# A change to a kernel

A Trainium2 kernel in raw Bass. Each change is traced through the code before it is run; then its result is given, and at the end why.

## The inputs

From the reference program:

~~~python
D_MODEL = 1024
BATCH = 1
SEQ = 512
DEPTH = 1
GRID_W = 64
CTX_LEN = 256
D_A = D_MODEL
HEAD_A = 64
H_A = D_A // HEAD_A
R_W = 64
R_A = 64
R_G = 128
SHIFT_W = 3
GN_EPS = 64e-5
D_B = D_MODEL
CHUNK = 128
G_B = 8
C_B = D_B // G_B
N_EXP = 16
CAP_FACTOR = 2
D_FF = 2 * D_MODEL
N_RWKV = 3 * D_A + 2 * R_W + 2 * R_A + R_G
N_IN = N_RWKV + 2 * D_B + 2 * D_MODEL
ALPHA = (2 * DEPTH) ** 0.25
BETA = (8 * DEPTH) ** -0.25
LN_EPS = 1e-5
_first_inputs = first_inputs
_narrow_inputs = first_inputs
DEPTH_2 = 2
N_EVEN = (DEPTH_2 + 1) // 2
N_ODD = DEPTH_2 // 2
EPS = 1e-6
DA_HEADS = 4
DA_HEAD_DIM = 64
DA_WIDTH = DA_HEADS * 2 * DA_HEAD_DIM
Q_BLOCK = 128
T5_BUCKETS = 32
T5_MAX_DIST = 128
LRU_WIDTH = D_MODEL // 2
LRU_BLOCKS = 8
LRU_BLOCK = LRU_WIDTH // LRU_BLOCKS
CONV_W = 4
CONV_PAD = (2, 1)
LRU_C = 8.0
EVEN_IN = 4 * DA_WIDTH + 2 * LRU_WIDTH
EVEN_MIX = DA_WIDTH + LRU_WIDTH
NA_HEADS = 16
NA_HEAD_DIM = 64
NA_WIDTH = NA_HEADS * NA_HEAD_DIM
NA_WIN_R = 8
NA_WIN_C = 16
def setup_inputs(seed=0):
    out = dict(first_inputs(seed))
    for name, value in second_inputs(seed + 1).items():
        if name != "x":
            out[name + "_2"] = value
    return out
def setup_inputs(seed=0):
    import zlib
    import numpy as np
    out = dict(_drawn_inputs(seed))
    spreads = {}
    factors = {'ada_b_2': 6.959,
     'norm_g_2': 8.0,
     'final_g_2': 8.519,
     't5_table_2': 8.0,
     'da_lam_2': 8.0,
     'da_subln_g_2': 8.0,
     'lru_conv_b_2': 8.0,
     'lru_w_a_2': 3.358,
     'lru_b_a_2': 47.69,
     'lru_b_x_2': 8.0,
     'na_rpb_2': 8.0}
    for name, (base, spread) in spreads.items():
        noise = np.random.default_rng([zlib.crc32(name.encode()), seed]).standard_normal(out[name].shape)
        drawn = base * np.exp(spread * noise) if base else spread * noise
        out[name] = __import__('jax').numpy.asarray(drawn.astype(out[name].dtype))
    for name, factor in factors.items():
        out[name] = (out[name] * factor).astype(out[name].dtype)
    return out
~~~

## The kernel

This version passes the check below. Parts that the changes do not touch are left out, as marked.

~~~python
from contextlib import ExitStack
import concourse.bass as bass
import numpy as np
from concourse import mybir
F32 = mybir.dt.float32
ALU = mybir.AluOpType
ACT = mybir.ActivationFunctionType
AX = mybir.AxisListType
P = 128
T, TC, D = 512, 256, 1024
TA = T + TC
KT = D // P
NX, NC_ = T // P, TC // P
NT = NX + NC_
HEAD = 64
# ... lines 16 to 20 left out
class Steps:
    def __init__(self, eng, sem, base=0):
        self.eng, self.sem, self.base, self.n = eng, sem, base, 0
    def then(self, ins):
        self.n += 1
        return ins.then_inc(self.sem, 1)
    def settle(self):
        self.eng.wait_ge(self.sem, self.base + self.n)
    def last(self, ins):
        self.then(ins)
        self.settle()
# ... lines 32 to 34 left out
        self.bank = [stack.enter_context(nc.psum_tensor(f"bank{i}", [P, 512], F32)) for i in range(8)]
# ... lines 36 to 47 left out
    def sb(self, name, shape, stack=None):
        return (stack or self.stack).enter_context(self.nc.sbuf_tensor(name, shape, F32))
# ... lines 50 to 57 left out
class Conditioning:
    W = 512
# ... lines 60 to 63 left out
        self.row = k.sb(name + "_row", [P, 2, self.W], s)
# ... lines 65 to 98 left out
        per = self.W // P
# ... lines 100 to 103 left out
class WeighedSums:
    W, SUMS = 512, 4
    def __init__(self, k, s, chunks, bank, loose):
        self.k, self.chunks = k, chunks
        per = self.W // P
        self.out = bank[:, 0:per * len(chunks)]
        self.w = k.sb("ws_w", [P, 2, KT // 2, self.W], s)
        self.sums = loose.rearrange("p (a n) -> p a n", a=self.SUMS)
# ... lines 112 to 115 left out
    def load(self, sp, i):
        w, c, _ = self.chunks[i]
        rows = w.rearrange("(p h j) n -> p h j n", h=2, j=KT // 2)
        for h in range(2):
            if i:
                sp.wait_ge(self.half_read[h], i)
            sp.dma_start(self.w[:, h], rows[:, h, :, c:c + self.W]).then_inc(self.half_in[h], 16)
    def weigh(self, dve, i):
        own = self.own = self.own or Steps(dve, self.steps)
        _, _, which = self.chunks[i]
# ... lines 126 to 145 left out
        per = self.W // P
# ... lines 147 to 152 left out
    def add_bias(self, dve, chunks, at, bias):
        per, which = self.W // P, self.chunks[chunks[0]][2]
# ... lines 155 to 158 left out
def stage_modulated_norm(k, hT, w_low, low_loaded, masks):
# ... lines 160 to 162 left out
    S = {n: k.sem("n1_" + n) for n in names}
    own_d, own_p = k.sem("n1_dve"), k.sem("n1_pool")
    with ExitStack() as s, nc.Block() as block:
# ... lines 166 to 189 left out
        sc = k.sb("sc", [P, KT, 3], s)
# ... lines 191 to 193 left out
        def _(sp):
# ... lines 195 to 199 left out
            for dst, src in small:
                sp.dma_start(dst, src).then_inc(S["rows_in"], 16)
# ... lines 202 to 206 left out
        def _(pool):
# ... lines 208 to 219 left out
            make_scan_masks(pool, Steps(pool, k.sem("mask_steps")), masks)
        @block.scalar
        def _(act):
# ... lines 223 to 252 left out
            for j in range(KT):
                act.activation(hT[:, j, T:TA], hT[:, j, T:TA], ACT.Identity, scale=sc[:, j, 1:2], bias=k.mod[:, j, 1:2]).then_inc(S["moved_c"], 1)
                if j in X_BY_ACT:
                    act.activation(hT[:, j, 0:T], hT[:, j, 0:T], ACT.Identity, scale=sc[:, j, 0:1], bias=k.mod[:, j, 0:1]).then_inc(S["moved_x"], 1)
        @block.vector
        def _(dve):
# ... lines 259 to 266 left out
            own.then(dve.scalar_tensor_tensor(masks["center"][:], k.head_ones[:], -1.0 / HEAD, k.ident[:], ALU.mult, ALU.add))
# ... lines 268 to 300 left out
            for j in range(KT):
                if j not in X_BY_ACT:
                    dve.tensor_scalar(hT[:, j, 0:T], hT[:, j, 0:T], sc[:, j, 0:1], k.mod[:, j, 0:1], ALU.mult, ALU.add).then_inc(S["moved_x"], 1)
# ... lines 304 to 332 left out
def shifted(own, dve, parts, w):
    for dst, z, n in parts:
        own.then(dve.tensor_scalar(dst, z, w[1], None, ALU.mult))
    own.settle()
    for dst, z, n in parts:
        own.then(dve.scalar_tensor_tensor(dst[:, 1:n], z[:, 0:n - 1], w[0], dst[:, 1:n], ALU.mult, ALU.add))
    own.settle()
    for dst, z, n in parts:
        own.then(dve.scalar_tensor_tensor(dst[:, 0:n - 1], z[:, 1:n], w[2], dst[:, 0:n - 1], ALU.mult, ALU.add))
    own.settle()
# ... lines 343 to 347 left out
def scan_masks(k, s):
    return dict(
# ... lines 350 to 353 left out
        center=k.sb("m_center", [P, P], s),
# ... lines 355 to 368 left out
    def keep(view, base, pattern, mult, fill=0.0, op=ALU.is_ge):
        return own.then(pool.affine_select(out=view, in_=view, compare_op=op, fill=fill, base=base,
                                           pattern=pattern, channel_multiplier=mult))
# ... lines 372 to 394 left out
class Scratch:
    def __init__(self, k, name, banks):
        self.banks, self.nth = banks, {}
        self.filled = [k.sem(f"{name}_filled{i}") for i in range(len(banks))]
        self.moved = [k.sem(f"{name}_moved{i}") for i in range(len(banks))]
    def take(self, pe, *what):
        n, R = len(self.nth), len(self.banks)
        self.nth[what] = n
        if n >= R:
            pe.wait_ge(self.moved[n % R], n // R)
        return self.banks[n % R]
    def fill(self, last, *what):
        last.then_inc(self.filled[self.nth[what] % len(self.banks)], 1)
    def read(self, eng, *what):
        n, R = self.nth[what], len(self.banks)
        eng.wait_ge(self.filled[n % R], n // R + 1)
        return self.banks[n % R]
    def free(self, last, *what):
        last.then_inc(self.moved[self.nth[what] % len(self.banks)], 1)
    def settled(self, eng, *what):
        n, R = self.nth[what], len(self.banks)
        eng.wait_ge(self.moved[n % R], n // R + 1)
def stage_scan(k, hT, w_low, low_loaded, th, da, sg, ya, spare, m, first_chunk, first_loaded, loose):
    nc, A = k.nc, k.A
    bank = k.bank
    names = """p_loaded a2_loaded w2_loaded wk_loaded wr_loaded wv_loaded g_loaded zeroed ones_made summed grown q_grown r_grown
        prod mask corr x_done part_moved xt0_done r_mm r_neg u_mm u_done z_mm z_done z_scaled y_mm y_copied
        proj shift par_done sq_done ss_root ss_inv inverse_wide kk_done t1_done kf_done akk_done ke_done be_done q_done
        rr_done g2_done rk_done vr_done rstd_done rstd_wide yn_done low_mm low_shift th_done sg_done""".split()
    S = {n: k.sem("scan_" + n) for n in names}
    own_d, own_p = k.sem("scan_dve"), k.sem("scan_pool")
    H = [slice(HEAD * h, HEAD * h + HEAD) for h in range(2)]
    O = H[::-1]
    XS, CS = slice(TC, TA), slice(0, TC)
    SEGMENTS = (CS, XS)
    GROUPS = STEPS // 4
    with ExitStack() as s:
        wj = first_chunk[:].rearrange("p j n -> p (j n)")[:, 0:3 * KT * P].rearrange("p (j i c) -> p j i c", j=KT, i=3)
# ... lines 433 to 438 left out
        kj = k.sb("kj", [P, TA], s)
        vj = k.sb("vj", [P, TA], s)
        vjr = k.sb("vjr", [P, TA], s)
        kkj = k.sb("kkj", [P, TA], s)
        rj = k.sb("rj", [P, T], s)
        length = k.sb("k_length", [P, TA // P, 2], s)
        ra = k.sb("ra", [P, 2, TA], s)
        bt = k.sb("bt", [P, 2, TA], s)
        kt = k.sb("kt", [P, 2, TA], s)
        sums = k.sb("sums", [P, 2, STEPS, 1 + HEAD], s)
        within = ya[:, 6:8, :].rearrange("p j t -> p (j t)")[:, 0:STEPS * (1 + HEAD)].rearrange("p (n t) -> p n t", t=1 + HEAD)
        qr = k.sb("qr", [P, 2, 2, 2, TA], s)
        rkr = loose[:, 0:2 * T].rearrange("p (a t) -> p a t", a=2)
        hr = k.sb("head_r_k", [P, P], s)
        g2 = k.sb("g2", [P, 2, 2, STEPS - 1], s)
        px = k.sb("px", [P, STEPS - CTX_STEPS, 2, 2, 2, HEAD], s)
        pc = k.sb("pc", [P, CTX_STEPS, 2, 2, HEAD], s)
        X = k.sb("X", [P, 2, 8, HEAD], s)
        XT = k.sb("XT", [P, GROUPS, 8, HEAD], s)
        pm = k.sb("pm", [P, 8, HEAD], s)
        tokK = k.sb("tokK", [P, STEPS, 2, HEAD], s)
        Z = k.sb("Z", [P, 2, 2, HEAD], s)
        yj, ysq = (loose[:, c:c + T] for c in (2 * T, 3 * T))
        rstd = k.sb("rstd", [P, 2 * NX], s)
        flat = spare[:].rearrange("p n c -> p (n c)")
        by_steps = lambda view: view.rearrange("p (n t) -> p n t", t=HEAD)
        per_step = lambda view: view.rearrange("p (n d c) -> p n d c", d=2, c=HEAD)
        tokV = per_step(flat[:, 0:2 * TA])
        tokB = per_step(flat[:, 2 * TA:4 * TA])
        sqj = flat[:, 4 * TA:5 * TA]
# ... lines 469 to 478 stand in the diff
        vec = lambda name: A[name].rearrange("l (n c) -> n l c", c=P)
        r_k = A["r_k"][0].rearrange("(n h) c -> n (h c)", h=2)
        a0 = A["a0"][0].rearrange("d (n c) -> n d c", c=P)
        w0 = A["w0"][0].rearrange("d (n c) -> n d c", c=P)
        w2 = A["w2"][0].rearrange("d r (n c) -> n d r c", c=P)
        a2 = A["a2"][0].rearrange("d r (n c) -> n d r c", c=P)
        g2w = A["g2"][0].rearrange("r (n c) -> n r c", c=P)
        live = lambda j: 0 <= j < KT
        cs = lambda n: slice(HEAD * n, HEAD * n + HEAD)
        TURNS = range(0, KT + 1)
        level_no = lambda j, g, l: (j * GROUPS + g) * LEVELS + l + 1
        step_no = lambda j, n: j * STEPS + n + 1
        z_no = lambda j, n: j * (STEPS - 1) + n + 1
        z_scaled_no = lambda j, n: j * (STEPS - 2) + n
        y_no = lambda j, n: j * (STEPS - CTX_STEPS) + n - CTX_STEPS + 1
        K_X, K_V, R_X, V_X = range(4)
        proj_no = lambda j, i: 4 * j + i + 1
        proj_bank = lambda j, i: Y if j == 0 and i in (K_V, V_X) else PROJ
# ... lines 497 to 504 stand in the diff
            return view.rearrange("p (n e i) -> p n e i", e=2, i=b)[:, :, odd, :]
        def blocks8(view, b, odd):
            return view.rearrange("p q (n e i) -> p q n e i", e=2, i=b)[:, :, :, odd, :]
        def part(n, d, l, i):
            if n < CTX_STEPS:
                return pc[:, n, d, l, :]
            return px[:, n - CTX_STEPS, d, l, i, :]
        @block.tensor
        def _(pe):
            mm = pe.matmul
            def turn_params(j):
                if live(j):
                    pe.wait_ge(S["p_loaded"], 160 * (j + 1))
                    o = sc.take(pe, "par", j)
                    sc.fill(pe.transpose(o[:, 0:18], prow[:], k.ident[0:18, 0:18]), "par", j)
            def weights_ready(j, name):
                pe.wait_ge(S[{"rate": "a2_loaded", "decay": "w2_loaded"}[name]], 32 * (j + 1))
            def from_low_rank(j, pair):
                banks = [sc.take(pe, name, j, 2 * context + d) for name, d, context in pair]
                for c in range(2):
                    for (name, d, context), o in zip(pair, banks):
                        w, low = (a2j, da) if name == "rate" else (w2j, th)
                        half = H[c ^ d]
                        out, tokens = (o[half, 0:TC], low[H[d], T:TA]) if context else (o[half, :], low[H[d], 0:T])
                        last = mm(out, w[H[d], half], tokens, start=True, stop=True)
                        if c:
                            sc.fill(last, name, j, 2 * context + d)
# ... lines 532 to 538 left out
            def project(j, which, piece, pieces=4):
                if not live(j):
                    return
                if piece == 0:
                    if which == K_X:
                        pe.wait_ge(S["wk_loaded"], 16 * (j + 1))
                    elif which == R_X:
                        pe.wait_ge(S["wr_loaded"], 16 * (j + 1))
                    elif which == K_V:
                        pe.wait_ge(S["wv_loaded"], 16 * (j + 1))
                    if j == 0 and which >= R_X:
# ... lines 550 to 555 stand in the diff
                    for c in range(4 * (piece % 2), 4 * (piece % 2) + 4):
                        last = mm(o, wj[:, c, i, :], hT[:, c, T:TA], start=(c == 0), stop=(c == KT - 1))
                else:
                    i = {K_X: 1, R_X: 0, V_X: 2}[which]
                    for c in range(KT // pieces * piece, KT // pieces * (piece + 1)):
                        last = mm(to[:], wj[:, c, i, :], hT[:, c, 0:T], start=(c == 0), stop=(c == KT - 1))
                if piece == pieces - 1:
                    last.then_inc(S["proj"], 1)
            def squares(j):
# ... lines 565 to 568 left out
                for t in range(NT):
                    for g in range(0, P, 32):
                        last = mm(o[g:g + 32, 2 * t:2 * t + 2], sqj[:, t * P + g:t * P + g + 32], k.head_ones[:, ::HEAD],
                                  start=True, stop=True, skip_group_check=True)
                sc.fill(last, "ks", j)
            def spread_inverse(j):
# ... lines 575 to 577 left out
                for i in range(2):
# ... lines 579 to 581 left out
                    sc.fill(last, "inverse", j, i)
# ... lines 583 to 586 left out
            def scores(j, n):
# ... lines 588 to 592 left out
                for i in range(2):
                    for d in range(2):
                        for l, left in enumerate((bt, kt)):
                            for h in H:
                                last = mm(z[h, i, d, l], left[h, d, cs(n + i)], qr[h, j % 2, 0, d, cs(n + i)], start=True, stop=True)
                sc.fill(last, "score", j, n)
# ... lines 599 to 742 left out
            def solve(j, n):
# ... lines 744 to 748 left out
                for d in range(2):
                    for h, c in zip(H, O):
                        last = mm(RU[h, cs(2 + d)], XT[c, n // 4, n % 4 * 2 + d, :], rn[c, d, :], start=(n == STEPS - 1 and d == 0), stop=True, skip_group_check=True)
# ... lines 752 to 760 left out
            def carry(j, n, d):
                for h in H:
                    mm(DZ[h, cs(d)], tokK[h, n, d, :], tokV[h, n, d, :], start=(d == 0), stop=False, skip_group_check=True)
            def read_out(j, n):
# ... lines 765 to 769 left out
                if n < STEPS - 1:
                    for d in range(2):
                        for h in H:
                            last = mm(DZ[h, cs(d)], tokB[h, n, d, :], U[h, d, :], start=False, stop=True, skip_group_check=True)
                    last.then_inc(S["z_mm"], 1)
            def values_ready(j, n):
                if n == CTX_STEPS and j:
                    pe.wait_ge(S["y_copied"], j)
                elif n == CTX_STEPS:
                    pe.wait_ge(S["shift"], shift_no(0, V_X))
            def read_values(j, n, d, i):
                t = (STEPS - 1 - n) if d else n - CTX_STEPS
                left, right = ((Z[:, n % 2, d, :], qr[:, j % 2, 1, d, cs(n)]),
                               (tokV[:, n, d, :], part(n, d, 1, 1)),
                               (U[:, d, :], part(n, d, 0, 1)))[i]
                for h in H:
                    last = mm(Y[h, cs(t)], left[h], right[h], start=(n == CTX_STEPS and d == 0 and i == 0), stop=(i == 2), skip_group_check=True)
                return last
            def bonus(j):
# ... lines 789 to 800 stand in the diff
                sc.settled(pe, "center", j)
                o = sc.take(pe, "var", j)
                for t in range(NX):
                    for g in range(0, P, 32):
                        last = mm(o[g:g + 32, 2 * t:2 * t + 2], ysq[:, t * P + g:t * P + g + 32], k.head_ones[:, ::HEAD],
                                  start=True, stop=True, skip_group_check=True)
                sc.fill(last, "var", j)
            def spread_rstd(j):
# ... lines 809 to 814 left out
                sc.fill(last, "rstd", j)
            def gate(j):
                if live(j):
# ... lines 818 to 821 left out
                    sc.fill(mm(o[:], g2j[:], sg[:], start=True, stop=True), "gate", j)
            def beside(j, at):
# ... lines 824 to 826 left out
                if at == (0, 0, 1):
                    project(b, K_X, 0)
                if at == (0, 1, 0):
                    project(b, K_X, 1)
                    bonus(j)
                if at == (0, 1, 1):
                    project(b, K_X, 2)
                if at == (0, 2, 1):
                    project(b, K_X, 3)
# ... lines 836 to 958 left out
        def _(sp):
            def load(dst, src, sem):
                sp.dma_start(dst, src).then_inc(S[sem], 16)
# ... lines 962 to 977 left out
            def columns(j, i, sem):
                load(wj[:, :, i, :], w_rkv[:, :, i, j, :], sem)
# ... lines 980 to 986 left out
            for b in range(1, KT + 1):
# ... lines 988 to 997 left out
                if live(b):
                    sp.wait_ge(S["proj"], proj_no(b - 1, K_V))
                    columns(b, 1, "wk_loaded")
                    sp.wait_ge(S["proj"], proj_no(b - 1, R_X))
                    columns(b, 0, "wr_loaded")
                    sp.wait_ge(S["proj"], proj_no(b - 1, V_X))
                    columns(b, 2, "wv_loaded")
            sp.wait_ge(S["proj"], proj_no(KT - 1, V_X))
# ... lines 1006 to 1009 left out
        def _(act):
# ... lines 1011 to 1016 left out
            def solved(j, n):
                if live(j):
                    act.wait_ge(S["u_mm"], step_no(j, n))
                    f(U, RU[:, P:2 * P].rearrange("p (d v) -> p d v", d=2), ACT.Copy).then_inc(S["u_done"], 1)
# ... lines 1021 to 1046 left out
            def tokens(j, name, g):
# ... lines 1048 to 1050 left out
                dst = {"V": tokV, "B": tokB, "K": tokK}[name][:, 4 * g:4 * g + 4]
# ... lines 1052 to 1071 left out
            def square(j):
                if live(j):
                    act.wait_ge(S["shift"], shift_no(j, K_V))
                    f(sqj, kj[:], ACT.Square, scale=col(j, 9)).then_inc(S["sq_done"], 1)
# ... lines 1076 to 1098 left out
            def shrink_r(j):
                if live(j):
                    f(by_steps(qr[:, j % 2, 1, 0, XS]), sums[:, 0, of_seg[1], 1:], ACT.Exp, scale=-KAPPA).then_inc(S["r_grown"], 1)
# ... lines 1102 to 1104 left out
            def copy_y(j):
                if live(j):
# ... lines 1107 to 1109 left out
                    f(yj[:], Y[:], ACT.Copy).then_inc(S["y_copied"], 1)
# ... lines 1111 to 1223 left out
        def _(pool):
# ... lines 1225 to 1239 left out
            def new_k(j):
# ... lines 1241 to 1243 left out
                pool.wait_ge(S["shift"], shift_no(j, K_V))
                tt(kt[:, 0, :], kt[:, 0, :], kj[:], ALU.mult)
                tt(kt[:, 1, CS], kt[:, 1, CS], kj[:, CS][:, ::-1], ALU.mult)
                tt(kt[:, 1, XS], kt[:, 1, XS], kj[:, XS][:, ::-1], ALU.mult).then_inc(S["kf_done"], 1)
# ... lines 1248 to 1254 left out
            def r_times_k(j):
# ... lines 1256 to 1264 left out
                tt(rkr[:, j % 2, :], qr[:, j % 2, 1, 0, XS], kt[:, 0, XS], ALU.mult).then_inc(S["rk_done"], 1)
            def reverse_v(j, seg):
                if not live(j):
                    return
                pool.wait_ge(S["shift"], shift_no(j, (K_V, V_X)[seg]))
# ... lines 1270 to 1272 left out
                pool.tensor_copy(vjr[:, c], vj[:, c][:, ::-1]).then_inc(S["vr_done"], 1)
# ... lines 1274 to 1291 left out
        def _(dve):
            tt, stt, ts = dve.tensor_tensor, dve.scalar_tensor_tensor, dve.tensor_scalar
            own = Steps(dve, own_d)
            col = lambda j, c: pcol[:, j % 3, c:c + 1]
            def mask(j, g, l):
                if live(j):
                    dve.wait_ge(S["prod"], level_no(j, g, l))
                    tt(pm[:], INV[:].rearrange("p (q t) -> p q t", q=8), m["level"][:, l, :].unsqueeze(1).to_broadcast([P, 8, HEAD]),
                       ALU.mult).then_inc(S["mask"], 1)
            def update(j, g, l):
# ... lines 1302 to 1306 left out
                if l < LEVELS - 1:
                    x = blocks8(X[:, (j * GROUPS + g) % 2], b, 0)
                    tt(x, x, z(INV), ALU.subtract)
                x = blocks8(XT[:, g], b, 1)
                tt(x, x, z(INVT), ALU.subtract).then_inc(S["x_done"], 1)
            def state(j, n):
                if live(j) and n < STEPS - 1:
# ... lines 1314 to 1319 left out
                    else:
                        dve.wait_ge(S["z_scaled"], z_scaled_no(j, n))
                        for d in range(2):
                            last = stt(new[:, d], DZ[:, cs(d)], g2[:, j % 2, d, n:n + 1], ZG[:, d], ALU.mult, ALU.add)
# ... lines 1324 to 1327 left out
            def params(j):
                if live(j):
                    z = sc.read(dve, "par", j)
                    sc.free(dve.tensor_copy(pcol[:, j % 3, 0:18], z[:, 0:18]), "par", j)
                    sc.settled(dve, "par", j)
                    ts(col(j, 18), col(j, 10), -1.0, 1.0, ALU.mult, ALU.add).then_inc(S["par_done"], 1)
            def shift(j, which):
# ... lines 1335 to 1351 stand in the diff
                    for dst, z, w in parts_:
                        mine.then(stt(dst[:, 1:TC], z[:, 0:TC - 1], w[0], dst[:, 1:TC], ALU.mult, ALU.add))
                    mine.settle()
                    for dst, z, w in parts_:
# ... lines 1356 to 1367 stand in the diff
                    sc.free(tt(rkr[:, j % 2, :], z[:], vj[:, XS], ALU.mult), "bonus", j)
            def parts(j, n):
                if not live(j):
                    return
                z = sc.read(dve, "score", j, n)
                if n >= CTX_STEPS:
                    if j:
# ... lines 1375 to 1384 left out
            def clamp(j):
                if live(j):
                    z = sc.read(dve, "ks", j)
                    sc.free(ts(length[:].rearrange("p t h -> p (t h)"), z[:, 0:2 * NT], 1e-12, None, ALU.max), "ks", j)
# ... lines 1389 to 1392 left out
            def unit_k(j):
                if not live(j):
                    return
                for i, c in ((0, slice(0, 512)), (1, slice(512, TA))):
                    z = sc.read(dve, "inverse", j, i)
                    sc.free(stt(kkj[:, c], kj[:, c], col(j, 9), z[:, 0:c.stop - c.start], ALU.mult, ALU.mult), "inverse", j, i)
            def rate_times_kk(j):
# ... lines 1400 to 1407 left out
                own.settle()
# ... lines 1409 to 1422 left out
            def scaled_r(j):
# ... lines 1424 to 1427 left out
                own.then(tt(qr[:, j % 2, 1, 0, XS], qr[:, j % 2, 1, 0, XS], rj[:], ALU.mult))
                tt(by_steps(qr[:, j % 2, 1, 1, XS]), by_steps(rj[:])[:, ::-1, :], by_steps(qr[:, j % 2, 0, 1, XS])[:, :, ::-1],
# ... lines 1430 to 1443 left out
            def normed(j):
                if not live(j):
                    return
                sc.settled(dve, "center", j)
                z = sc.read(dve, "rstd", j)
                sc.free(tt(yj[:], yj[:], z[:], ALU.mult), "rstd", j)
                sc.settled(dve, "rstd", j)
                sc.settled(dve, "bonus", j)
                stt(yj[:], yj[:], col(j, 12), rkr[:, j % 2, :], ALU.mult, ALU.add).then_inc(S["yn_done"], 1)
            def gated(j):
                if live(j):
                    z = sc.read(dve, "gate", j)
                    dve.wait_ge(S["yn_done"], j + 1)
                    sc.free(stt(ya[:, j, :], yj[:], col(j, 13), z[:], ALU.add, ALU.mult), "gate", j)
            def beside(j, at):
# ... lines 1459 to 1463 left out
                if at == (0, 1, 1):
                    bonus(j)
                if at == (0, 3, 0):
                    shift(b, K_X)
                if at == (1, 0, 0):
                    inverse_deviation(a)
                if at == (1, 0, 1):
                    running_sums(b, 0)
                if at == (1, 1, 1):
                    normed(a)
                if at == (1, 2, 1):
                    shift(b, K_V)
                if at == (1, 3, 0):
                    gated(a)
                if at == (1, 3, 1):
                    clamp(b)
                if at == (1, 4, 0):
                    invert(b)
                if at == (1, 4, 1):
                    running_sums(b, 1)
                if at == (2, 0, 1):
                    unit_k(b)
                if at == (2, 1, 1):
                    rate_times_kk(b)
# ... lines 1488 to 1490 left out
                if at == (2, 2, 1):
                    parts(b, 0)
                    parts(b, 2)
                    shift(b, R_X)
# ... lines 1495 to 1499 left out
                if at == (2, 4, 1):
                    shift(b, V_X)
            def low_shift(f):
                dve.wait_ge(S["low_mm"], f + 1)
                mine = Steps(dve, S["low_shift"], low_no(f - 1) if f else 0)
                dst = (th, da, sg)[f]
                parts_ = [(dst[:, 0:T], low_bank[f][0], T)]
                if f != LOW_GATE:
                    parts_.append((dst[:, T:TA], low_bank[f][1], TC))
                shifted(mine, dve, parts_, [k.cols2[:, 61 + 3 * i + f:62 + 3 * i + f] for i in range(3)])
            def prologue():
                low_shift(LOW_DECAY)
                params(0)
                shift(0, K_X)
                running_sums(0, 0)
                running_sums(0, 1)
                shift(0, K_V)
# ... lines 1517 to 1544 left out
def stage_merge(k, hT, ya, x1, retired, first_chunk, first_loaded, ring1, u, ys, gates, xn, aff, ring, w_in_ex, loose):
    nc, A = k.nc, k.A
    bank = k.bank
# ... lines 1548 to 1559 left out
    at = {o[:2]: i for i, o in enumerate(outs)}
# ... lines 1561 to 1569 left out
    S = {n: k.sem("mg_" + n) for n in names}
    w_loaded = [first_loaded, k.sem("mg_w1")]
    own_d = k.sem("mg_dve")
    with ExitStack() as s, nc.Block() as block:
        slots = [first_chunk, ring1]
        rows = k.sb("mg_wide", [P, 2, D], s)
        swT, gate_bias = (rows[:, i, :].rearrange("p (g q) -> p g q", q=P) for i in range(2))
        gain = k.sb("gain", [P, 2, D], s)
        row = k.sb("gt1_row", [P, D], s)
# ... lines 1579 to 1717 left out
        def _(act):
            for i, (kind, n, _) in enumerate(outs):
# ... lines 1720 to 1722 left out
                if kind == "v":
                    dst, fn = v[:, n % NX, n // NX * 512:n // NX * 512 + 512], ACT.Gelu
                elif kind == "u":
                    dst, fn = u[:, n, :], ACT.Gelu
                else:
                    dst, fn = gates[:, n, :], ACT.Sigmoid
                    if n == 0:
                        act.wait_ge(S["w_turned"], 2)
                act.activation(dst, bank[i % NB][:], fn).then_inc(S["moved_act"], 1)
# ... lines 1732 to 1734 left out
            for r in range(4):
                act.wait_ge(S["rows_mm"], r + 1)
                act.activation(rows[:, r // 2, 512 * (r % 2):512 * (r % 2) + 512], bank[4 + r][:], ACT.Copy).then_inc(S["rows_moved"], 1)
# ... lines 1738 to 1754 left out
            act.wait_ge(S["shifted"], 1)
# ... lines 1756 to 1758 left out
        def _(dve):
# ... lines 1760 to 1856 left out
            dve.tensor_tensor(aff[:], logits, top[:].unsqueeze(2).to_broadcast([P, NX, N_EXP]), ALU.subtract).then_inc(S["shifted"], 1)
# ... lines 1858 to 1860 left out
def norm_rows(dve, own, x, st, mv, rs, stats, std, n_std, center=True):
# ... lines 1862 to 1883 left out
def stage_experts(k, x1, xn, aff, ring, w_in, hT, ev_w, ev_loaded):
    nc, A, bank = k.nc, k.A, k.bank
# ... lines 1886 to 1889 left out
    S = {n: k.sem("ex_" + n) for n in names}
    own_d, own_p = k.sem("ex_dve"), k.sem("ex_pool")
    chunks = expert_chunks(A)
    with ExitStack() as s, nc.Block() as block:
        mine = k.sb("aff_mine", [P, NX, 2], s)
# ... lines 1895 to 1908 left out
        row = k.sb("gt2_row", [P, D], s)
# ... lines 1910 to 1946 left out
        def _(pe):
# ... lines 1948 to 1960 left out
            def both(q, i, outs, lhs, width, first, last):
# ... lines 1962 to 2122 left out
        def _(dve):
# ... lines 2124 to 2153 left out
            def places(q):
# ... lines 2155 to 2161 left out
                dve.tensor_tensor(gplace[:], place[:], mine[:].unsqueeze(3).to_broadcast(every), ALU.mult).then_inc(S["placed"], 1)
# ... lines 2163 to 2234 left out
DA_HEADS, LRU_C, LAM_INIT = 4, 8.0, 0.8 - 0.6
# ... lines 2236 to 2241 left out
def stage_even_mixer(k, hT, mixT, w, w_loaded, retired, x, ahead):
    nc, A, bank = k.nc, k.A, k.bank
# ... lines 2244 to 2247 left out
    S = {n: k.sem("ev_" + n) for n in names}
    own_d, own_p = k.sem("ev_dve"), k.sem("ev_pool")
    E = {n: k.sem("eo_" + n) for n in "w_in row_mm row_moved made gated added square root normed turned moved_a moved_d gain_made".split()}
# ... lines 2251 to 2256 left out
    W = T + 2 + 1
# ... lines 2258 to 2261 left out
    with ExitStack() as s, nc.Block() as block:
# ... lines 2263 to 2266 left out
        row = k.sb("eo_row", [P, 2, 512], s)
        gated = k.sb("eo_gated", [P, 2, 512], s)
        rows = gated[0:DA_HEADS].rearrange("p a n -> p (a n)")
# ... lines 2270 to 2305 left out
        def _(sp):
# ... lines 2307 to 2317 left out
            sp.dma_start(bias_rows.ap(), rows).then_inc(S["bias_stored"], 16)
# ... lines 2319 to 2324 left out
            for j in range(1, DA_HEADS):
                for turn, i in enumerate(ORDER):
                    sp.wait_ge(S["proj"], 1 + (j - 1) * 6 + turn + 1)
                    sp.dma_start(w[:, i], w_in[j, i]).then_inc(w_loaded[i], 16)
                gates(j)
            sp.wait_ge(S["proj"], 1 + DA_HEADS * 6)
            for i, (dst, src) in enumerate(ahead):
                sp.dma_start(dst, src).then_inc(odd_loaded[i], 16)
# ... lines 2333 to 2364 left out
        def _(pe):
            mm = pe.matmul
            def project(t, turn, half):
# ... lines 2368 to 2382 left out
                if half:
                    last.then_inc(S["proj"], 1)
# ... lines 2385 to 2431 left out
            def step(j, more):
                halves = [(i, h) for i in range(6) for h in range(2)]
# ... lines 2434 to 2496 left out
            pe.wait_ge(E["gated"], 1)
            output(6, (*READY, AFTER_B, AFTER_A)).then_inc(E["made"], 1)
            turn_rows(1)
            pe.wait_ge(E["gated"], 2)
            output(7, (*READY, AFTER_B, AFTER_A)).then_inc(E["made"], 1)
            turn_rows(2)
            pe.wait_ge(E["gated"], 4)
# ... lines 2504 to 2508 left out
        def _(act):
# ... lines 2510 to 2517 left out
            def move_xb(t):
                act.wait_ge(S["proj"], 1 + t * 6 + 1)
                act.wait_ge(S["conv_done"], 1 + t)
                f(xp[:, 2:2 + T], bank[0][:], ACT.Copy).then_inc(S["xb_moved"], 1)
            def move_gb(t):
                act.wait_ge(S["proj"], 1 + t * 6 + 2)
                f(mixT[:, DA_HEADS + t, :], bank[1][:], ACT.Silu).then_inc(S["gb_moved"], 1)
            def move_ga(t):
                act.wait_ge(S["proj"], 1 + t * 6 + 3)
# ... lines 2527 to 2584 left out
            def move_turned(t):
                if t == 0:
                    act.wait_ge(E["gain_made"], 1)
                for j in range(4):
                    act.wait_ge(E["turned"], 2 * t + 1)
                    dst, src = placed(t, j)
                    f(dst, src, ACT.Identity, scale=rms_gain[:, j:j + 1], bias=k.mod[:, RMS + j, 2:3]).then_inc(E["moved_a"], 1)
# ... lines 2592 to 2600 left out
        def _(dve):
            tt, stt, ts = dve.tensor_tensor, dve.scalar_tensor_tensor, dve.tensor_scalar
# ... lines 2603 to 2638 left out
            def move(t, i):
                dve.wait_ge(S["proj"], 1 + t * 6 + 4 + i)
# ... lines 2641 to 2644 left out
            def score(own, j, n):
                view = bias[:, j, T - P - n * P:2 * T - P - n * P]
                for m in range(2):
                    dve.wait_ge(S["logits"], 1 + j * 8 + 2 * n + m + 1)
                    stt(l[:, n % 2, m, :], bank[2 + m][:], HEAD ** -0.5, view, ALU.mult, ALU.add).then_inc(S["scored"], 1)
                dve.wait_ge(S["scored"], 1 + j * 8 + 2 * n + 2)
                own.last(dve.tensor_reduce(top[:, n % 2, :], l[:, n % 2], AX.X, ALU.max))
                ts(top[:, n % 2, :], top[:, n % 2, :], -1.0, None, ALU.mult).then_inc(S["top_done"], 1)
            def weigh(own, j, n):
# ... lines 2654 to 2660 left out
                stt(attn[:, n % 2, :], l[:, n % 2, 1, :], t[:, 1:2], attn[:, n % 2, :], ALU.mult, ALU.add).then_inc(S["attn_done"], 1)
            def convolve(own, j):
# ... lines 2663 to 2674 left out
                stt(xc[:], xp[:, 3:3 + T], cols[:, 3:4], xc[:], ALU.mult, ALU.add).then_inc(S["conv_done"], 1)
# ... lines 2676 to 2682 left out
            def step(j, more):
# ... lines 2684 to 2696 left out
                for n in range(NX):
                    ts(o[:, n, :], bank[5][:, n * P:n * P + P], ss[:, n:n + 1], None, ALU.mult).then_inc(S["o_done"], 1)
# ... lines 2699 to 2703 left out
                stt(mixT[:, j, :], bank[4][:], subln[:, 0:1], mixT[:, j, :], ALU.mult, ALU.mult).then_inc(S["a_mixed"], 1)
# ... lines 2705 to 2708 left out
            def add_output(i):
                t, c = i // 2, slice(512 * (i % 2), 512 * (i % 2) + 512)
                dve.wait_ge(E["made"], i + 1)
                tt(gated[:, i % 2, :], bank[OUT_BANK[i]][:], row[:, i % 2, :], ALU.mult).then_inc(E["gated"], 1)
                dve.wait_ge(E["gated"], i + 1)
                tt(x[:, t, c], x[:, t, c], gated[:, i % 2, :], ALU.add).then_inc(E["added"], 1)
            def normalise(t):
                dve.wait_ge(E["root"], t + 1)
                tail.last(dve.reciprocal(squares[:, t:t + 1], squares[:, t:t + 1]))
                ts(xn[:, t, :], x[:, t, :], squares[:, t:t + 1], None, ALU.mult).then_inc(E["normed"], 1)
            def move_turned(t):
                for j in range(4, KT):
                    dve.wait_ge(E["turned"], 2 * t + 2)
                    dst, src = placed(t, j)
                    ts(dst, src, rms_gain[:, j:j + 1], k.mod[:, RMS + j, 2:3], ALU.mult, ALU.add).then_inc(E["moved_d"], 1)
# ... lines 2724 to 2742 left out
NA_HEADS, ROWS, COLS, WIN = 16, T // HEAD, HEAD, 16
KEY_COLS = 8
QUERY_COLS = 16
KEY_BLOCK = ROWS * KEY_COLS
def odd_columns(A):
    return A["odd_w_in_2"][0].rearrange("(i p) (s n c) -> n s p i c", p=P, s=4, n=NA_HEADS // 2)
def stage_odd_mixer(k, hT, mixT, w, w_loaded, x, out):
    nc, A, bank = k.nc, k.A, k.bank
# ... lines 2751 to 2753 left out
    S = {n: k.sem("na_" + n) for n in names}
    bias_in = [k.sem(f"na_bias_in{p}") for p in range(2)]
    own_d, own_p = k.sem("na_dve"), k.sem("na_pool")
    E = {n: k.sem("no_" + n) for n in "w_in gain_in row_moved made gated added first_square offset square root scaled stored".split()}
# ... lines 2758 to 2763 left out
    W = 2 * COLS
# ... lines 2765 to 2774 left out
    with ExitStack() as s, nc.Block() as block:
# ... lines 2776 to 2790 left out
        row = k.sb("no_row", [P, 2, 512], s)
        gated = k.sb("no_gated", [P, 2, 512], s)
# ... lines 2793 to 2796 left out
        def _(sp):
# ... lines 2798 to 2801 left out
            def columns(j):
                for i in range(4):
                    sp.wait_ge(S["proj"], 1 + (j - 1) * 4 + i + 1)
# ... lines 2805 to 2828 left out
        def _(pool):
            own = Steps(pool, own_p)
            pool.tensor_copy(outer[:], hT[:].rearrange("p j (b c) -> p j b c", c=KEY_BLOCK)[:, :, ::T // KEY_BLOCK - 1, :]).then_inc(S["outer_made"], 1)
# ... lines 2832 to 2843 left out
            def add_mask(p):
                for h in range(2):
                    near = bias[:, p, h, ::-1, ::-1].rearrange("p r (b c) -> p b r c", c=KEY_COLS)
                    for f, (lo, hi) in enumerate(((1, 4), (0, 4), (0, 3))):
                        wide = [P, hi - lo, ROWS, KEY_COLS]
                        away = mask[:, f, :].rearrange("p (b c) -> p b c", c=KEY_COLS)[:, lo:hi].unsqueeze(2).to_broadcast(wide)
                        dst = masked[:, p, h, f, 0:(hi - lo) * KEY_BLOCK].rearrange("p (b r c) -> p b r c", r=ROWS, c=KEY_COLS)
                        pool.tensor_tensor(dst, near[:, lo:hi], away, ALU.add).then_inc(S["bias_masked"], 1)
# ... lines 2852 to 2860 left out
        def _(pe):
            mm = pe.matmul
            def project(j, i, half):
# ... lines 2864 to 2872 left out
                for t in range(4 * half, 4 * half + 4):
                    if i == 2:
                        for n in range(NX):
                            at = (2 * n - 1) * KEY_BLOCK
                            tokens = hT[:, t, at:at + P] if n else outer[:, t].rearrange("p b c -> p (b c)")
# ... lines 2878 to 2881 left out
                if half:
                    last.then_inc(S["proj"], 1)
# ... lines 2884 to 2960 left out
        def _(act):
            f = act.activation
            def move_v(j, p):
                act.wait_ge(S["proj"], 1 + j * 4 + 3)
                f(v[:, p].rearrange("p n c -> p (n c)"), bank[2][:], ACT.Copy).then_inc(S["v_moved"], 1)
            def move_g(j, p):
                act.wait_ge(S["proj"], 1 + j * 4 + 4)
# ... lines 2968 to 3019 left out
        def _(dve):
            tt, stt, ts = dve.tensor_tensor, dve.scalar_tensor_tensor, dve.tensor_scalar
# ... lines 3022 to 3028 left out
            def move_qk(j, p, i):
                dve.wait_ge(S["proj"], 1 + j * 4 + 1 + i)
# ... lines 3031 to 3037 left out
            def score(own, j, p, n):
                for h in range(2):
# ... lines 3040 to 3042 left out
                    stt(z, bank[h][:, 0:width(n)], HEAD ** -0.5, masked[:, p, h, FORM[n], 0:width(n)], ALU.mult, ALU.add).then_inc(S["scored"], 1)
                    dve.wait_ge(S["scored"], 1 + j * 8 + 2 * n + h + 1)
                    own.last(dve.tensor_reduce(top[:, n % 2, h:h + 1], z, AX.X, ALU.max))
                    ts(top[:, n % 2, h:h + 1], top[:, n % 2, h:h + 1], -1.0, None, ALU.mult).then_inc(S["top_done"], 1)
            def normal(own, j, n):
                for h in range(2):
# ... lines 3049 to 3052 left out
                    ts(z, z, t, None, ALU.mult).then_inc(S["p_done"], 1)
# ... lines 3054 to 3080 left out
            def add_output(i):
                t, c = i // 2, slice(512 * (i % 2), 512 * (i % 2) + 512)
                dve.wait_ge(E["made"], i + 1)
                tt(gated[:, i % 2, :], bank[OUT_BANK[i]][:], row[:, i % 2, :], ALU.mult).then_inc(E["gated"], 1)
                dve.wait_ge(E["gated"], i + 1)
                tt(x[:, t, c], x[:, t, c], gated[:, i % 2, :], ALU.add).then_inc(E["added"], 1)
            def start_of_sum(t):
                dve.wait_ge(E["first_square"], t + 1)
                ts(offset[:, t:t + 1], squares[:, t, 0:1], 1.0 / D, RMS_EPS, ALU.mult, ALU.add).then_inc(E["offset"], 1)
            def scale(t):
                dve.wait_ge(E["root"], t + 1)
                tail.last(dve.reciprocal(squares[:, t, 1:2], squares[:, t, 1:2]))
                for h in range(2):
                    c = slice(512 * h, 512 * h + 512)
                    stt(x[:, t, c], x[:, t, c], squares[:, t, 1:2], gain[:, c], ALU.mult, ALU.mult).then_inc(E["scaled"], 1)
# ... lines 3096 to 3104 left out
def two_block_program(nc, A, out):
    with ExitStack() as stack:
# ... lines 3107 to 3113 left out
        with ExitStack() as moe:
            hT = chunked(arena[:, 0:KT * TA])
# ... lines 3116 to 3140 left out
        hT = h2T
# ... lines 3142 to 3160 left out
~~~

## The check

Each version is built for the chip and then run in the instruction-level simulator with its race detector on. The run must end, and the outputs must be finite and agree with the reference within bounds. A version can fail by a data race, a semaphore race, a deadlock, NaN or inf, wrong values, a read of memory that it has not written, or a refusal by the build. The simulator fills memory that was never written with NaN and refuses most reads of bytes that still belong to an earlier tile.

## Change 1, to the kernel above

~~~diff
--- before.py
+++ after.py
@@ -469,10 +469,10 @@
         U = flat[:, 5 * TA:5 * TA + P].rearrange("p (d c) -> p d c", d=2)
         rn = flat[:, 5 * TA + P:5 * TA + 2 * P].rearrange("p (d c) -> p d c", d=2)
         ZG = k.sb("ZG", [P, 2, HEAD], s)[:]
-        Y, RU, INV, INVT, PROJ = (bank[i] for i in range(5))
+        Y, RU, INV, INVT, PROJ, PROJ2 = (bank[i] for i in range(6))
         DZ = RU[:, 2 * P:3 * P]
         RIGHT = INVT[:, 2 * P:3 * P]
-        sc = Scratch(k, "scratch", bank[5:8])
+        sc = Scratch(k, "scratch", bank[6:8])
         block = s.enter_context(nc.Block())
         w_rkv = A["w_in"][0, :, 0:3 * D].rearrange("(i p) (s n c) -> p i s n c", p=P, s=3, n=KT)
         taps = A["shift_conv"][0, :, 0:3 * D].rearrange("w (s n c) -> n w s c", s=3, n=KT)
@@ -497,8 +497,9 @@
         LOW_DECAY, LOW_RATE, LOW_GATE = range(3)
         low_bank = {LOW_DECAY: (INVT[:], INV[:, TC:2 * TC]), LOW_RATE: (RU[:], INV[:, 0:TC]), LOW_GATE: (RU[:], None)}
         low_no = lambda f: (6, 12, 15)[f]
-        SHIFTED = 15
-        shift_no = lambda j, i: SHIFTED * j + (3, 9, 12, 15)[i]
+        FIRST_SHIFTS, SHIFTS = (3, 9, 12, 15), (6, 12, 18, 24)
+        shift_no = lambda j, i: FIRST_SHIFTS[i] if j == 0 else FIRST_SHIFTS[-1] + SHIFTS[-1] * (j - 1) + SHIFTS[i]
+        OVER = T // 2 + 1
         def steps_of(j, s):
             return (j - 1, 8) if s == 0 else (j, 4 * (s - 1))
         def blocks(view, b, odd):
@@ -550,6 +551,21 @@
                         pe.wait_ge(S["shift"], shift_no(0, which - 2))
                     elif j:
                         pe.wait_ge(S["shift"], shift_no(j, which - 1) if which else shift_no(j - 1, V_X))
+                if j:
+                    if which == K_V:
+                        i, both, n = (1, 2), (slice(T, TA), slice(T, TA)), TC
+                    else:
+                        i, both, n = ({K_X: 1, R_X: 0, V_X: 2}[which],) * 2, (slice(0, OVER), slice(T - OVER, T)), OVER
+                    for c in range(KT // pieces * piece, KT // pieces * (piece + 1)):
+                        for swap in range(2):
+                            for half in H:
+                                for r, to in enumerate((PROJ, PROJ2)):
+                                    rows = H[r ^ swap]
+                                    last = mm(to[half, 0:n], wj[rows, c, i[r], half], hT[rows, c, both[r]],
+                                              start=(c == swap == 0), stop=(c == KT - 1 and swap == 1), skip_group_check=True)
+                    if piece == pieces - 1:
+                        last.then_inc(S["proj"], 1)
+                    return
                 to = proj_bank(j, which)
                 if which == K_V:
                     i, o = (1, to[:, 0:TC]) if piece < 2 else (2, to[:, TC:2 * TC])
@@ -789,12 +805,16 @@
                 if live(j):
                     pe.wait_ge(S["rk_done"], j + 1)
                     o = sc.take(pe, "bonus", j)
-                    sc.fill(mm(o[:], hr[:], rkr[:, j % 2, :], start=True, stop=True), "bonus", j)
+                    for h in H:
+                        last = mm(o[h, :], hr[h, h], rkr[h, j % 2, :], start=True, stop=True)
+                    sc.fill(last, "bonus", j)
             def center(j):
                 if live(j):
                     pe.wait_ge(S["y_copied"], j + 1)
                     o = sc.take(pe, "center", j)
-                    sc.fill(mm(o[:], m["center"][:], yj[:], start=True, stop=True), "center", j)
+                    for h in H:
+                        last = mm(o[h, :], m["center"][h, h], yj[h, :], start=True, stop=True)
+                    sc.fill(last, "center", j)
             def variance(j):
                 if not live(j):
                     return
@@ -1335,17 +1355,31 @@
                 if not live(j):
                     return
                 dve.wait_ge(S["proj"], proj_no(j, which))
-                mine = Steps(dve, S["shift"], shift_no(j, which - 1) if which else SHIFTED * j)
+                mine = Steps(dve, S["shift"], shift_no(j, which - 1) if which else shift_no(j - 1, V_X) if j else 0)
                 taps_of = lambda i: [col(j, 3 * t + i) for t in range(3)]
+                def shifted_halves(dst, w):
+                    a, b, h = PROJ[:, 0:OVER], PROJ2[:, 0:OVER], T // 2
+                    mine.then(ts(dst[:, 0:h], a[:, 0:h], w[1], None, ALU.mult))
+                    mine.then(ts(dst[:, h:T], b[:, 1:OVER], w[1], None, ALU.mult))
+                    mine.settle()
+                    mine.then(stt(dst[:, 1:h], a[:, 0:h - 1], w[0], dst[:, 1:h], ALU.mult, ALU.add))
+                    mine.then(stt(dst[:, h:T], b[:, 0:h], w[0], dst[:, h:T], ALU.mult, ALU.add))
+                    mine.settle()
+                    mine.then(stt(dst[:, 0:h], a[:, 1:OVER], w[2], dst[:, 0:h], ALU.mult, ALU.add))
+                    mine.then(stt(dst[:, h:T - 1], b[:, 2:OVER], w[2], dst[:, h:T - 1], ALU.mult, ALU.add))
+                    mine.settle()
                 z_of = proj_bank(j, which)
                 if which == K_X:
                     if j:
                         dve.wait_ge(S["ke_done"], 2 * j)
-                    shifted(mine, dve, [(kj[:, XS], z_of[:], T)], taps_of(1))
+                        shifted_halves(kj[:, XS], taps_of(1))
+                    else:
+                        shifted(mine, dve, [(kj[:, XS], z_of[:], T)], taps_of(1))
                 elif which == K_V:
                     if j:
                         sc.settled(dve, "tokV", j - 1, 0)
-                    parts_ = ((kj[:, CS], z_of[:, 0:TC], taps_of(1)), (vj[:, CS], z_of[:, TC:2 * TC], taps_of(2)))
+                    z_k, z_v = (PROJ[:, 0:TC], PROJ2[:, 0:TC]) if j else (z_of[:, 0:TC], z_of[:, TC:2 * TC])
+                    parts_ = ((kj[:, CS], z_k, taps_of(1)), (vj[:, CS], z_v, taps_of(2)))
                     for dst, z, w in parts_:
                         mine.then(ts(dst, z, w[1], None, ALU.mult))
                     mine.settle()
@@ -1356,12 +1390,17 @@
                         mine.then(stt(dst[:, 0:TC - 1], z[:, 1:TC], w[2], dst[:, 0:TC - 1], ALU.mult, ALU.add))
                     mine.settle()
                 elif which == R_X:
-                    shifted(mine, dve, [(rj[:], z_of[:], T)], taps_of(0))
+                    if j:
+                        shifted_halves(rj[:], taps_of(0))
+                    else:
+                        shifted(mine, dve, [(rj[:], z_of[:], T)], taps_of(0))
                 else:
                     if j:
                         sc.settled(dve, "tokV", j - 1, 1)
                         sc.settled(dve, "tokV", j - 1, 2)
-                    shifted(mine, dve, [(vj[:, XS], z_of[:], T)], taps_of(2))
+                        shifted_halves(vj[:, XS], taps_of(2))
+                    else:
+                        shifted(mine, dve, [(vj[:, XS], z_of[:], T)], taps_of(2))
             def bonus(j):
                 if live(j):
                     z = sc.read(dve, "bonus", j)
~~~

### Trace

**Step 1. Hunks in order.**
- Bank names: `PROJ2` is bank 5, and `sc` shrinks from banks 5..7 to 6..7 (R = 3 becomes 2).
- Counts of `S["shift"]`: `FIRST_SHIFTS`, `SHIFTS`, `shift_no`, and `OVER = 257`.
- `project` for j ≥ 1: 64x64 matmuls into banks 4 and 5, reading `wj` and `hT`.
- `bonus` and `center` on PE: one K=128 matmul becomes two of K=M=64.
- DVE `shift`: new base, `shifted_halves`, and the K_V sources `PROJ` and `PROJ2`.
- The R_X and V_X branches use `shifted_halves` for j ≥ 1.

**Step 2. Bank 5.** Does anything else in this stage write it? `low_bank` names INVT, INV and RU (banks 3, 1, 2 with INV again). `proj_bank` gives Y or PROJ. `sc` now starts at `bank[6:8]`. The other stages that name bank 5 have their own Block. No printed line inside the scan conflicts with it.

**Step 3. Shift counts.** j=0: `shifted` with one part makes 3 increments and K_V makes 2·3 = 6, so the totals are 3, 9, 12, 15, equal to `FIRST_SHIFTS`. j=1: `shifted_halves` has three pairs, 6 increments, and K_V makes 6, so the totals are 21, 27, 33, 39. `shift_no(1, i)` = 15 + 24·0 + (6, 12, 18, 24) gives the same. j=7: the base is 15 + 24·6 = 159, which is `shift_no(6, V_X)` = 15 + 24·5 + 24. The base expression parses as `shift_no(j, which-1) if which else (shift_no(j-1, V_X) if j else 0)`. For K_X of j=1 it is 15, and for j=0 it is 0. Each `mine.settle()` therefore waits for an exact total. The printed users (Pool, ACT, PE) all go through `shift_no`. The counts agree.

**Step 4. Values of the projection.** Take K_X, j=1, piece 0: c = 0, 1. At c=0, swap=0, half H0: PROJ[0:64, 0:257] gets rows 0:64 of `wj[..., 1, 0:64]` with tokens 0:257, and PROJ2[0:64] gets rows 64:128 with tokens 255:512. Then come the same for half H1. At swap=1 the row halves exchange, so each bank and half has summed all 128 rows. At c=7, swap=1, `stop` is set. The weight and moving operands share the rows slice, hence the same start partition.

`start=(c == swap == 0)` is true once per bank and half. Does one start erase another's bits? The PSUM Accumulation page of the Trainium skill says that the clearing covers the bank on the 32-partition quadrants written. H0 and H1 are different quadrants and the banks differ, so nothing already summed is lost. The width of 257 fp32 is within 512.

K_V: `i = (1, 2)`, both context slices T:TA, n=256: PROJ holds k and PROJ2 holds v. DVE reads exactly `z_k = PROJ[:, 0:TC]` and `z_v = PROJ2[:, 0:TC]`.

**Step 5. Row tiles in one bank.** The swap makes both row tiles write the same bank and quadrants. Can they overlap? Order: (row 0, PROJ[H0]), (row 1, PROJ2[H0]), (row 0, PROJ[H1]), (row 1, PROJ2[H1]), (row 1, PROJ[H0]), (row 0, PROJ2[H0]), and so on. The skill's PSUM page warns that different row tiles writing one bank × quadrant at once collide. The fifth needs array tile (64, 0), which the second occupied. The second was issued after the first, and the TensorE page says that matmuls start and complete in program order, so the first has ended when the second has.

The sixth meets PROJ2[H0], written by the second, which tile reuse does not order so directly: it uses tile (0, 0), last held by the first. It starts after the fifth, though, and the fifth needed the second's tile, so the second is over. The same holds for H1 and at the next c, where the row halves exchange again (row 0 into PROJ[H0] after row 1, with the two matmuls of the other half between). At that boundary the seventh and eighth are (row 1, PROJ[H1]) and (row 0, PROJ2[H1]), and the ninth, (row 0, PROJ[H0]), needs the sixth's tile; the sixth follows the fifth. This rests on tile occupancy, not on a semaphore, and remains the thinnest point of order.

**Step 6. Reuse of PROJ and PROJ2.** The piece 0 wait for j ≥ 1 is `shift_no(j, which - 1) if which else shift_no(j - 1, V_X)`. K_X of j=1 waits for 15, R_X for 27. That total includes the reads of both banks, since K_V's six steps read both. PE therefore overwrites after DVE has finished. The other way, DVE waits for `proj_no(j, which)`, posted by the last matmul, which completes last.

**Step 7. Weights.** K_V now touches slot 2 of `wj` at piece 0, where it waits `wv_loaded` at 16(j+1). K_X and K_V both read slot 1, and SP reloads it only after `proj_no(b-1, K_V)`. Slots 0 and 2 are reloaded after R_X and V_X. Covered.

**Step 8. `shifted_halves`.** a holds tokens 0..256, b tokens 255..511. Centre tap: dst[0:256] from a[0:256], dst[256:512] from b[1:257] (tokens 256..511). Left tap: dst[1:256] from a[0:255]; dst[256:512] from b[0:256] (tokens 255..510). Right tap: dst[0:256] from a[1:257]; dst[256:511] from b[2:257] (tokens 257..511, 255 elements on each side). Token 0 has no left neighbour and token 511 no right one, as in `shifted`. The two instructions of each pair write disjoint halves, and a settle stands between pairs. Each has one tensor from PSUM, which VectorE allows.

**Step 9. `bonus` and `center`.** Are the dropped off-diagonal blocks zero? `center` is `ident - head_ones/64`, and `head_ones[:, ::HEAD]` picks one column per head, so it is block diagonal. `hr` is the per-head r_k matrix by name and by the `(h c)` layout; its filling lines are left out. Output halves go to different quadrants, and `scores` uses the same tile pairing. The fill sits on the second matmul, which finishes last.

**Step 10. Two scratch banks.** `take` number n now waits for the release of n-2. Counts: `moved[n % 2] >= n // 2`, fill and read likewise, each bank serial, so no increment can be mistaken for another. `from_low_rank` takes banks for a printed `pair`, and the inverse takes its banks one by one over i = 0, 1; two banks hold either. `variance` waits `settled("center")` before its take, which is after a release.

Could DVE stall before `unit_k(b)` at (2, 0, 1) on a product that PE issues behind a blocked take? Most of PE's schedule is left out, so the printed lines show no such cycle and cannot exclude one. It would be the deadlock to fear.

**Step 11. Weighing.** Token ranges, counts, start flags and load waits all hold. The riskiest new access is the row-tile swap into the same quadrants, closed by in-order matmul completion and the reuse of the array tile. The narrower scratch ring is the second risk. The forecast is that the version passes, with deadlock and a bank conflict as the remaining ways to fail.

Verdict before the run: it passes the check (chance of passing: 69 in 100).

### Result

The version failed with a data race.

~~~text
PsumBankConflict: PSUM bank conflict (core 0): PE WRITE(bank4) and the earlier PE WRITE(bank4) both use PSUM bank 4, partitions 0-31, and nothing orders them: the earlier instruction is PE instruction #395 and engine PE is only synchronized with PE instructions through #353. PSUM collision: two Tensor Engine matmuls from different row tiles (stationary operands at SBUF partitions 0 and 64, tiling mode 64x64) write the same PSUM bank quadrant (partitions 0-63 and 0-63) without ordering. The PE array runs different row tiles of one tiling mode concurrently; on trn2 this is NRT error 1004 (PSUM_COLLISION) at 4 or more fp32 columns per matmul and silently wrong sums at 1-2 columns.
Prior Instruction I-770 :  PE Matmult wait:S[scan_shift]>=15 out=[dt.float32@bank4_set:[[512, 64], [1, 257]]] in=[dt.float32@arena_set:[[16384, 64], [1, 257]], dt.float32@arena_set+12416:[[16384, 64], [1, 64]]] start_tensor_calc=True stop_tensor_calc=False tile_size=(64, 64) tile_position=(0, 0) 
Current Instruction I-774 :  PE Matmult out=[dt.float32@bank4_set:[[512, 64], [1, 257]]] in=[dt.float32@arena_set+1048576:[[16384, 64], [1, 257]], dt.float32@arena_set+1060992:[[16384, 64], [1, 64]]] start_tensor_calc=False stop_tensor_calc=False tile_size=(64, 64) tile_position=(64, 0) 
~~~

## Trying a fix

PE instruction #395 is the earlier write, I-770: row tile 0 into `PROJ[H0]`, bank 4. I-774, four matmuls later, is row tile 64 into those partitions. PE is synchronized only through #353, so nothing orders the pair. The added `for swap in range(2)` with `rows = H[r ^ swap]` brings this about. Step 5 noticed the pair, but its inference from tile occupancy supplies no completion wait. PROJ2, the other half and every change of `c` repeat the slip. Each row exchange needs a semaphore wait. Running one swap over a piece's columns, then the other, and reversing the order in odd pieces leaves one exchange per piece. This keeps the 64x64 tiles. `bonus` and `center` give each row tile its own quadrants.

~~~diff
--- before.py
+++ after.py
@@ -421,5 +421,5 @@
         prod mask corr x_done part_moved xt0_done r_mm r_neg u_mm u_done z_mm z_done z_scaled y_mm y_copied
         proj shift par_done sq_done ss_root ss_inv inverse_wide kk_done t1_done kf_done akk_done ke_done be_done q_done
-        rr_done g2_done rk_done vr_done rstd_done rstd_wide yn_done low_mm low_shift th_done sg_done""".split()
+        rr_done g2_done rk_done vr_done rstd_done rstd_wide yn_done low_mm low_shift th_done sg_done rows_turned""".split()
     S = {n: k.sem("scan_" + n) for n in names}
     own_d, own_p = k.sem("scan_dve"), k.sem("scan_pool")
@@ -514,4 +514,5 @@
         def _(pe):
             mm = pe.matmul
+            row_turns = Steps(pe, S["rows_turned"])
             def turn_params(j):
                 if live(j):
@@ -557,11 +558,14 @@
                     else:
                         i, both, n = ({K_X: 1, R_X: 0, V_X: 2}[which],) * 2, (slice(0, OVER), slice(T - OVER, T)), OVER
-                    for c in range(KT // pieces * piece, KT // pieces * (piece + 1)):
-                        for swap in range(2):
+                    order = (1, 0) if piece % 2 else (0, 1)
+                    for swap in order:
+                        if swap == order[1]:
+                            row_turns.last(last)
+                        for c in range(KT // pieces * piece, KT // pieces * (piece + 1)):
                             for half in H:
                                 for r, to in enumerate((PROJ, PROJ2)):
                                     rows = H[r ^ swap]
                                     last = mm(to[half, 0:n], wj[rows, c, i[r], half], hT[rows, c, both[r]],
-                                              start=(c == swap == 0), stop=(c == KT - 1 and swap == 1), skip_group_check=True)
+                                              start=(c == swap == 0), stop=(c == KT - 1 and swap == order[1]), skip_group_check=True)
                     if piece == pieces - 1:
                         last.then_inc(S["proj"], 1)
~~~

The wait covers the last matmul before each exchange, and matmuls complete in order, so the other row tile starts after every earlier write to its bank. The next piece begins with the same rows. Start remains at `c == swap == 0`; stop moves to the last swap. One semaphore is added where the shorter scratch ring dropped two. The wait depends only on an earlier PE instruction. A deadlock over two scratch banks could still have been hidden. Chance of passing: 80 in 100.

The patched version deadlocked.

~~~text
DeadlockException: Deadlock detected!
simulate(): machine quiescent with 45 timeline(s) still parked — deadlock:
  core 0 I-15002: parked on SemWait { wait: SyncWait { sync_type: semaphore, id: 201, ant_name: Some("scratch_moved1"), wait_mode: sem_ge_imm, wait_value: Some(39), wait_reg: None }, receive_overhead_ns: 0 }
  core 0 I-15364: parked on SemWait { wait: SyncWait { sync_type: semaphore, id: 161, ant_name: Some("scan_r_mm"), wait_mode: sem_ge_imm, wait_value: Some(16), wait_reg: None }, receive_overhead_ns: 8 }
  core 0 I-15366: parked on DeviceAcquire { device: Engine { engine: Activation, component: WAIT_STAGE }, role: OTHER, parts: DeviceParts { mask: 65535, mode: 0 } }
  core 0 I-15368: parked on DeviceAcquire { device: Engine { engine: Activation, component: WAIT_STAGE }, role: OTHER, parts: DeviceParts { mask: 65535, mode: 0 } }
[cut]
~~~

### A second try, on top of the first

The first fault is gone as far as this run got: the bank conflict at I-774 no longer appears, and a deadlock that it hid now shows. I-15002 is parked on `scratch_moved1` >= 39. With R = 2 that is `take` number 79 (bank 79 % 2, count 79 // 2), or a `settled` on number 77; both need 77 freed. ACT waits for `scan_r_mm` >= 16, likely a product behind that take on PE; the message is cut. The line `bank[6:8]` set it off: under three banks, take 79 needs only 76. Bank 5 must return to `sc`, so the projection gets one bank. Its 64x64 tiles can stay: the row tiles write opposite halves of PROJ, all tokens in order, and the wait separates exchanges. K_V may clear only once per half.

~~~diff
--- before.py
+++ after.py
@@ -470,8 +470,8 @@
         rn = flat[:, 5 * TA + P:5 * TA + 2 * P].rearrange("p (d c) -> p d c", d=2)
         ZG = k.sb("ZG", [P, 2, HEAD], s)[:]
-        Y, RU, INV, INVT, PROJ, PROJ2 = (bank[i] for i in range(6))
+        Y, RU, INV, INVT, PROJ = (bank[i] for i in range(5))
         DZ = RU[:, 2 * P:3 * P]
         RIGHT = INVT[:, 2 * P:3 * P]
-        sc = Scratch(k, "scratch", bank[6:8])
+        sc = Scratch(k, "scratch", bank[5:8])
         block = s.enter_context(nc.Block())
         w_rkv = A["w_in"][0, :, 0:3 * D].rearrange("(i p) (s n c) -> p i s n c", p=P, s=3, n=KT)
@@ -555,7 +555,7 @@
                 if j:
                     if which == K_V:
-                        i, both, n = (1, 2), (slice(T, TA), slice(T, TA)), TC
+                        parts = ((1, slice(T, TA), slice(0, TC)), (2, slice(T, TA), slice(TC, 2 * TC)))
                     else:
-                        i, both, n = ({K_X: 1, R_X: 0, V_X: 2}[which],) * 2, (slice(0, OVER), slice(T - OVER, T)), OVER
+                        parts = (({K_X: 1, R_X: 0, V_X: 2}[which], slice(0, T), slice(0, T)),)
                     order = (1, 0) if piece % 2 else (0, 1)
                     for swap in order:
@@ -563,9 +563,9 @@
                             row_turns.last(last)
                         for c in range(KT // pieces * piece, KT // pieces * (piece + 1)):
-                            for half in H:
-                                for r, to in enumerate((PROJ, PROJ2)):
-                                    rows = H[r ^ swap]
-                                    last = mm(to[half, 0:n], wj[rows, c, i[r], half], hT[rows, c, both[r]],
-                                              start=(c == swap == 0), stop=(c == KT - 1 and swap == order[1]), skip_group_check=True)
+                            for n, (i, tokens, cols) in enumerate(parts):
+                                for r, rows in enumerate(H):
+                                    half = H[r ^ swap]
+                                    last = mm(PROJ[half, cols], wj[rows, c, i, half], hT[rows, c, tokens],
+                                              start=(c == swap == n == 0), stop=(c == KT - 1 and swap == order[1]), skip_group_check=True)
                     if piece == pieces - 1:
                         last.then_inc(S["proj"], 1)
@@ -1363,5 +1363,5 @@
                 taps_of = lambda i: [col(j, 3 * t + i) for t in range(3)]
                 def shifted_halves(dst, w):
-                    a, b, h = PROJ[:, 0:OVER], PROJ2[:, 0:OVER], T // 2
+                    a, b, h = PROJ[:, 0:OVER], PROJ[:, T - OVER:T], T // 2
                     mine.then(ts(dst[:, 0:h], a[:, 0:h], w[1], None, ALU.mult))
                     mine.then(ts(dst[:, h:T], b[:, 1:OVER], w[1], None, ALU.mult))
@@ -1383,5 +1383,5 @@
                     if j:
                         sc.settled(dve, "tokV", j - 1, 0)
-                    z_k, z_v = (PROJ[:, 0:TC], PROJ2[:, 0:TC]) if j else (z_of[:, 0:TC], z_of[:, TC:2 * TC])
+                    z_k, z_v = z_of[:, 0:TC], z_of[:, TC:2 * TC]
                     parts_ = ((kj[:, CS], z_k, taps_of(1)), (vj[:, CS], z_v, taps_of(2)))
                     for dst, z, w in parts_:
~~~

The scratch ring has the three banks with which the first kernel passed, and the projection order is unchanged, so the circular wait should go. At any time each row tile owns one half of PROJ, and `row_turns` orders exchanges. `T - OVER` is 255, so `b` still starts at token 255 and the shift counts hold. For K_V the second group finds cleared bits and overwrites. One more semaphore than the original is the main new risk. Chance of passing: 85 in 100.

The patched version passed the check.

The run confirms that the printed program passes with one bank for the projection and three for scratch; it was not run on a chip. The wait between row tiles cures the first fault. Given up are PROJ2 and running four array tiles at once. "Bank 5 must return to `sc`" is too strong. "ACT waits" is inferred, and the product behind the take guesses at left-out lines. That I-15002 is a `take` and not a `settled` is not shown either: a `settled` on number 77 needs 77 freed with three banks too, so "set it off" is an inference.

## Why change 1 failed

The deciding rule is on the PSUM page of the Trainium skill: different row tiles may not write one bank × quadrant at once, and software must order them. Before the change these lines were safe because every projection matmul took all 128 rows, hence a single row tile.

A chip is exposed too: the page reports error 1004 for such pairs at 4 or more fp32 columns, and here there are 257. How often this exact spacing collides is not run.

The second fault follows another rule. A ring of R banks lets a producer run only R fills ahead of the release, so R may shrink only if the release that each take waits for does not depend on work that the producer issues after that take. The original order passed with three scratch banks.

The trace in hindsight. Step 5 went wrong. It found the very pair, then closed it with "The fifth needs array tile (64, 0), which the second occupied", assuming that a tile is not entered until its earlier matmul has finished writing. The TensorE page gives completion in program order, yet it also has one matmul's drain overlap the next one's fill, so the fifth may be in the array while the first and second still drain. In-order completion is not exclusion in time. The PSUM page, quoted in the same step, leaves the ordering to software, and the printed loop has no wait between `swap` 0 and 1. That was enough before the run.

Step 11 repeats the error when it calls the swap closed by completion order and tile reuse. Step 2 also swaps two bank numbers: `RU` is bank 1 and `INV` is bank 2; nothing rests on it, since neither is bank 5. The recounts of steps 3, 4 and 8 hold.

Step 10's fear of deadlock was borne out once the row tiles were ordered: the first try kept two scratch banks and stopped on a scratch release. The printed lines do not show the whole cycle, so leaving that question open was right. The patched version has three scratch banks and passed, though the same patch also changed the layout of the projection.

To carry over. When a contraction is split into row tiles, list for each PSUM bank and quadrant the row tile of every matmul that writes it. Two different ones of one tiling mode may collide unless a wait or an explicit drain between them covers the completion of the earlier, whatever the program order or the reuse of array tiles. When a bank is taken from a ring to make room, check again that every release can come before the take that waits for it.
